# A change to a kernel

A Trainium2 kernel in Tile. Each change is traced through the code before it is run; then its result is given, and at the end why.

## The inputs

From the reference program:

~~~python
D_MODEL = 1024
BATCH = 1
SEQ = 256
DEPTH = 2
GRID_W = 64
CTX_LEN = 256
N_MIXERS = 3
N_MOD = 6
EPS = 1e-6
RET_HEADS = 4
RET_DK = D_MODEL // RET_HEADS
RET_DV = 2 * RET_DK
RET_CHUNK = 128
ROPE_BASE = 10000.0
LRU_WIDTH = (4 * D_MODEL // 3) // 128 * 128
LRU_BLOCKS = 8
LRU_BS = LRU_WIDTH // LRU_BLOCKS
LRU_CONV = 4
LRU_C = 8.0
NA_HEADS = 16
NA_HD = D_MODEL // NA_HEADS
NA_KH = 8
NA_KW = 16
FFN_DIM = (8 * D_MODEL // 3 + 127) // 128 * 128
FFN_CONV = 3
kernel_name = 'hybrid_dit_retention_rglru_natten'
_drawn_inputs = setup_inputs
def setup_inputs(seed: int = 0) -> dict:
    key = jax.random.key(seed)
    ks = iter(jax.random.split(key, 40))
    f32 = jnp.float32
    def nrm(shape, scale):
        return jax.random.normal(next(ks), shape, f32) * scale
    n_ret = len(range(0, DEPTH, N_MIXERS))
    n_lru = len(range(1, DEPTH, N_MIXERS))
    n_na = len(range(2, DEPTH, N_MIXERS))
    ret_logit0 = jnp.asarray(np.log(2.0 ** (5.0 + np.arange(RET_HEADS)) - 1.0), f32)
    a0 = jax.random.uniform(next(ks), (n_lru, 2, LRU_WIDTH), f32, 0.9, 0.999)
    return {
        'x': nrm((BATCH, SEQ, D_MODEL), 1.0),
        'c': nrm((BATCH, D_MODEL), 1.0),
        'ctx': nrm((BATCH, CTX_LEN, D_MODEL), 1.0),
        'c_ctx': nrm((D_MODEL,), 1.0),
        'ada_w': nrm((DEPTH, D_MODEL, N_MOD * D_MODEL), 0.5 * D_MODEL ** -0.5),
        'ada_b': nrm((DEPTH, N_MOD * D_MODEL), 0.02),
        'norm_mix': 1.0 + nrm((DEPTH, D_MODEL), 0.05),
        'norm_ffn': 1.0 + nrm((DEPTH, D_MODEL), 0.05),
        'ffn_w_up': nrm((DEPTH, D_MODEL, 2 * FFN_DIM), D_MODEL ** -0.5),
        'ffn_conv_w': nrm((DEPTH, FFN_CONV, 2 * FFN_DIM), FFN_CONV ** -0.5),
        'ffn_conv_b': nrm((DEPTH, 2 * FFN_DIM), 0.02),
        'ffn_w_down': nrm((DEPTH, FFN_DIM, D_MODEL), FFN_DIM ** -0.5),
        'ret_w_in': nrm((n_ret, D_MODEL, 2 * RET_HEADS * RET_DK + 2 * RET_HEADS * RET_DV), D_MODEL ** -0.5),
        'ret_logit_decay': ret_logit0 + nrm((n_ret, 2, RET_HEADS), 0.1),
        'ret_gn': 1.0 + nrm((n_ret, RET_HEADS * RET_DV), 0.05),
        'ret_w_out': nrm((n_ret, RET_HEADS * RET_DV, D_MODEL), (RET_HEADS * RET_DV) ** -0.5),
        'lru_w_in': nrm((n_lru, D_MODEL, 2 * LRU_WIDTH), D_MODEL ** -0.5),
        'lru_conv_w': nrm((n_lru, LRU_CONV, LRU_WIDTH), LRU_CONV ** -0.5),
        'lru_conv_b': nrm((n_lru, LRU_WIDTH), 0.02),
        'lru_gate_w': nrm((n_lru, 2, 2, LRU_BLOCKS, LRU_BS, LRU_BS), LRU_BS ** -0.5),
        'lru_gate_b': nrm((n_lru, 2, 2, LRU_WIDTH), 0.02),
        'lru_lambda': jnp.log(a0 / (1.0 - a0)),
        'lru_w_out': nrm((n_lru, LRU_WIDTH, D_MODEL), LRU_WIDTH ** -0.5),
        'na_w_qkv': nrm((n_na, D_MODEL, 3 * D_MODEL), D_MODEL ** -0.5),
        'na_rpb': nrm((n_na, NA_HEADS, 2 * NA_KH - 1, 2 * NA_KW - 1), 0.05),
        'na_w_out': nrm((n_na, D_MODEL, D_MODEL), D_MODEL ** -0.5),
        'final_norm': 1.0 + nrm((D_MODEL,), 0.05),
    }
def setup_inputs(seed=0):
    import zlib
    import numpy as np
    out = dict(_drawn_inputs(seed))
    spreads = {}
    factors = {'norm_ffn': 2.691,
     'ffn_conv_b': 6.927,
     'ret_gn': 4.917,
     'lru_conv_b': 3.216,
     'lru_gate_b': 42.801}
    for name, (base, spread) in spreads.items():
        noise = np.random.default_rng([zlib.crc32(name.encode()), seed]).standard_normal(out[name].shape)
        drawn = base * np.exp(spread * noise) if base else spread * noise
        out[name] = __import__('jax').numpy.asarray(drawn.astype(out[name].dtype))
    for name, factor in factors.items():
        out[name] = (out[name] * factor).astype(out[name].dtype)
    return out
~~~

## The kernel

This version passes the check below. Parts that the changes do not touch are left out, as marked.

~~~python
from collections import deque
from contextlib import ExitStack
import concourse.bass as bass
import concourse.tile as tile
from concourse import mybir
F32 = mybir.dt.float32
F32R = mybir.dt.float32r
AF = mybir.ActivationFunctionType
ALU = mybir.AluOpType
P = 128
D = 1024
KD = D // P
NT = 512
NS = 256
HEADS = 4
DV = 512
FF = 2816
FCH = FF // P
FA = FCH // 2
W = 1280
WCH = W // P
LBS = 160
EPS = 1e-6
UNIT = 1024
PIECE = 2048
GRID_W = 64
PAR = {}
NPAR = 0
# ... lines 29 to 34 left out
    NPAR += _w
CST = {}
NCST = 0
for _n, _w in (("ident", 128), ("sel", 24), ("cos", 512), ("sin", 512), ("dist", 384), ("dpos", 384),
               ("dneg", 384)):
    CST[_n] = (NCST, _w)
    NCST += _w
def gate_ks(c):
    base, r = c // 5 * 5, c % 5
    return [base + k for k in range(max(r - 1, 0), min(r + 1, 4) + 1)]
def qk_cols(h):
    return [2 * h, 2 * h + 1, 8 + 2 * h, 8 + 2 * h + 1]
ADA_GROUPS = {"g1": (0, [4, 5]), "f0": (0, [6, 7, 8, 9, 10, 11]), "l1": (1, list(range(11))), "f1": (1, [11])}
LRU_SEQ = [t if len(t) == 1 else (t[0], *map(int, t[1:])) for t in """
x4 y0 y1 x5 g00 g01 x6 g10 g11 s
y2 g20 x7 g21 y3 g30 x8 g31 s
y4 g40 x9 g41 y5 g50 g51 s
y6 g60 y7 g61 g70 g71 s
g80 g81 y8 g90 g91 y9 s""".split()]
def make_plan():
    blocks, marks = [], {}
    def mat(name, ks, cs, kouter=False):
        ks, cs = list(ks), list(cs)
        blocks.extend((name, k, c) for k in ks for c in cs) if kouter else \
            blocks.extend((name, k, c) for c in cs for k in ks)
    def ada(name, at, step=16):
        bs = ADA_GROUPS[name][1]
        for i in range(2 * len(bs)):
            marks.setdefault(at + step * i, []).append((name, i // 2, i % 2))
    marks[0] = [("k", 0, 0)]
    marks[16] = [("k", k, 0) for k in (1, 2)]
    marks[32] = [("k", k, 0) for k in (3, 4, 5)]
    marks[48] = [("k", k, 0) for k in (6, 7)]
    ada("g1", 64)
    ada("f0", 128)
    def out(h):
        mat("ret_out", range(4 * h, 4 * h + 4), range(KD))
    for h in range(HEADS):
        if h == 0:
            mat("ret_in", range(KD), qk_cols(0) + [32, 33], True)
            mat("ret_in", range(KD), [34])
        else:
            mat("ret_in", range(KD), qk_cols(h))
            if h < 3:
                out(h - 1)
            mat("ret_in", range(KD), [32 + 4 * h])
        mat("ret_in", range(KD), range(16 + 4 * h, 20 + 4 * h), True)
        mat("ret_in", range(KD), range(32 + 4 * h + (3 if h == 0 else 1), 36 + 4 * h))
    out(2)
    out(3)
    def ffn(layer):
        up, down = f"up{layer}", f"down{layer}"
        if layer == 0:
            ada("l1", len(blocks) + 16)
        for part in range(2):
            ms = list(range(part * FA, part * FA + FA))
            if part == 0:
                mat(up, range(KD), (0, FCH, 1, 1 + FCH), True)
                ms = ms[2:]
            for m in ms:
                mat(up, range(KD), (m, m + FCH))
            if layer == 0 or part == 1:
                mat(down, range(part * FA, part * FA + FA) if layer == 0 else range(FCH), range(KD))
    ffn(0)
    mat("lru_in", range(KD), range(WCH, WCH + 4), True)
    for kind, *idx in LRU_SEQ:
        if kind == "g":
            for g in range(2):
                mat(f"gate{idx[1]}{g}", gate_ks(idx[0]), [idx[0]])
        elif kind in "xy":
            mat("lru_in", range(KD), [idx[0] + (WCH if kind == "x" else 0)])
    mat("lru_out", range(WCH - 2), range(KD - 1), True)
    mat("lru_out", range(WCH - 2, WCH), range(KD - 1))
    mat("lru_out", range(WCH), [KD - 1])
    p = (len(blocks) + 15) // 16 * 16
    marks[p] = [("f1", 0, i) for i in range(2)]
    ffn(1)
    assert len(blocks) % 8 == 0
    pieces = []
    for i in range(0, len(blocks), 16):
        pieces.extend(("ada",) + m for m in marks.get(i, []))
        pieces.append(("blk", i))
    assert sum(p[0] == "ada" for p in pieces) == 48
    return blocks, pieces
BLOCKS, PIECES = make_plan()
WBUFS = 5
class Net:
    def __init__(self, ctx, tc, wpk, xt, cv, par, cst, out):
        self.tc, self.nc, self.out = tc, tc.nc, out
        self.d_w, self.d_x, self.d_c, self.d_par, self.d_cst = wpk, xt, cv, par, cst
        self.cp = ctx.enter_context(tc.tile_pool(name="cp", bufs=1))
        self.wp = ctx.enter_context(tc.tile_pool(name="wp", bufs=WBUFS))
        self.gp = ctx.enter_context(tc.tile_pool(name="gp", bufs=1))
        self.pp = ctx.enter_context(tc.tile_pool(name="pp", bufs=8, space=bass.MemoryType.PSUM))
        self.nslot = 56
        self.uid = 0
        self.raw, self.units = {}, {}
        self.npiece = self.nunit = self.nlo = self.pos = self.npast = 0
        self.held, self.ahead, self.spread = None, 0, False
        self.piece_of = {p[1] // 16: i for i, p in enumerate(PIECES) if p[0] == "blk"}
        self.bg, self.lagq, self.due, self.now = deque(), deque(), [], 0
        self.ada_ps = {}
    def slot(self, shape=None, dt=F32, name="t"):
        self.uid += 1
        return self.gp.tile(shape or [P, NT], dt, tag="s", name=f"{name}_{self.uid}", bufs=self.nslot)
    def ps(self, shape=None, name="ps"):
        self.uid += 1
        return self.pp.tile(shape or [P, NT], F32, tag="ps", name=f"{name}_{self.uid}")
    def const(self, shape, dt=F32, name="c"):
        self.uid += 1
        return self.cp.tile(shape, dt, tag=f"{name}_{self.uid}", name=f"{name}_{self.uid}")
    def pc(self, name, i=0, n=1):
        o = PAR[name][0] + i
        return self.par[:, o:o + n]
    def cc(self, name, a=0, n=None):
        w = CST[name][1]
        return self.cst[name][:, a:w if n is None else a + n]
    def defer(self, *fns):
        self.bg.extend(fns)
    def after(self, n, fn):
        self.due.append((self.now + n, fn))
    def lag(self, fn):
        self.lagq.append(fn)
        if len(self.lagq) > 1:
            self.lagq.popleft()()
    def sync(self):
        while self.lagq:
            self.lagq.popleft()()
    def tick(self, n=1):
        self.now += 1
        self.sync()
        ready = [f for t, f in self.due if t <= self.now]
        self.due = [(t, f) for t, f in self.due if t > self.now]
        for f in ready:
            f()
        for _ in range(min(n, len(self.bg))):
            self.bg.popleft()()
    def flush(self):
        while self.bg:
            self.bg.popleft()()
        self.sync()
    def load_pieces(self, upto):
        while self.npiece <= min(upto, len(PIECES) - 1):
            i = self.npiece
            if PIECES[i][:2] == ("ada", "k"):
                self.raw[i] = [self.slot(name="ak") for _ in range(4)]
                for j, r in enumerate(self.raw[i]):
                    self.nc.sync.dma_start(r, self.d_w[i, :, j * NT:(j + 1) * NT])
                self.npiece += 1
                continue
            n = PIECE if PIECES[i][0] == "ada" else min(PIECE, (len(BLOCKS) - PIECES[i][1]) * P)
            r = self.wp.tile([P, PIECE], F32, tag="raw", name=f"raw{i}", bufs=4)
            self.nc.sync.dma_start(r[:, :n], self.d_w[i, :, :n])
            self.raw[i] = r
            self.npiece += 1
    def prep_units(self, upto):
        first = (self.pos - 1) // 8 if self.held is None else self.held // 8
        last = min(len(BLOCKS) // 8 - 1, max(first, 0) + WBUFS - 1)
        while self.nunit <= min(upto + 1, last):
            u = self.nunit
            pi = self.piece_of[u // 2]
            self.pass_ada(pi)
            self.load_pieces(pi + 1)
            r = self.raw[pi][:, (u % 2) * UNIT:(u % 2 + 1) * UNIT]
            hi = self.wp.tile([P, UNIT], F32R, tag="whi", name=f"whi{u}")
            if self.spread and u % 3 == 1:
                self.nc.gpsimd.tensor_copy(hi, r)
            else:
                self.nc.scalar.copy(hi, r)
            self.units[u] = (r, hi)
            self.nunit += 1
        while self.nlo <= min(upto, last):
            r, hi = self.units[self.nlo]
            lo = self.wp.tile([P, UNIT], F32R, tag="wlo", name=f"wlo{self.nlo}")
# ... lines 209 to 211 left out
    def blk(self, key, n=1):
        b = self.pos
        for q in range(n):
            assert BLOCKS[b + q] == (key[0], key[1], key[2] + q), (BLOCKS[b + q], key)
        self.pos += n
        u = b // 8
        self.prep_units(u + self.ahead)
        hi, lo = self.units[u]
        o = (b % 8) * P
        return hi[:, o:o + n * P], lo[:, o:o + n * P]
    def mm3(self, ps, w, x, start, stop):
        mm = self.nc.tensor.matmul
        mm(ps, w[0], x[0], start=start, stop=False)
        mm(ps, w[0], x[1], start=False, stop=False)
        mm(ps, w[1], x[0], start=False, stop=stop)
    def gemm(self, name, ks, c, rhs, n):
        ps = self.ps()
        ws = {}
        for part in range(len(rhs(ks[0]))):
            for i, k in enumerate(ks):
                if part == 0:
                    ws[k] = self.blk((name, k, c))
                o, x = rhs(k)[part]
                self.mm3(ps[:, o:o + x[0].shape[-1]], ws[k], x, i == 0, i == len(ks) - 1)
        return ps
    def blocks(self, name, ks, cs, kouter=False):
        ks, cs = list(ks), list(cs)
        self.held = self.pos
        return [(k, c) for k in ks for c in cs] if kouter else [(k, c) for c in cs for k in ks]
    def split(self, src, hi, lo):
        self.nc.scalar.copy(hi, src)
        self.lag(lambda: self.nc.vector.tensor_tensor(lo, src, hi.bitcast(F32), ALU.subtract))
    def pass_ada(self, pi):
        while self.npast < pi:
            p = PIECES[self.npast]
            if p[0] == "ada" and p[1] not in ("k", "f1"):
                self.ada_piece(self.npast)
            self.npast += 1
    def ada_piece(self, pi):
        _, name, i, half = PIECES[pi]
        layer, bs = ADA_GROUPS[name]
        self.load_pieces(pi + 1)
        r = self.raw[pi]
        first, last = (i, half) == (0, 0), (i, half) == (len(bs) - 1, 1)
        if first:
            self.ada_ps[name] = self.ps(name="ada")
        ps = self.ada_ps[name]
        for j in range(4):
            k = half * 4 + j
            self.nc.tensor.matmul(ps[32 * j:32 * j + 32, :], self.strip[:, k, 30 - 2 * i:62 - 2 * i],
                                  r[:, j * 512:(j + 1) * 512], start=first, stop=last,
                                  tile_position=(0, 32 * j))
        if last:
            rows = self.slot(name="adarow")
            def down():
                self.nc.scalar.copy(rows, ps)
            def up():
                p2 = self.ps([P, 4, 24], name="adat")
                for q in range(4):
                    self.nc.tensor.matmul(p2[:, q, :], rows[:, q * P:(q + 1) * P], self.cc("sel"),
                                          start=True, stop=True)
                for i, b in enumerate(bs):
                    for s in range(2):
                        self.nc.vector.tensor_tensor(self.mod[layer][:, 4 * b:4 * b + 4, s], p2[:, :, 2 * i + s],
                                                     self.pc("ada_b", 48 * layer + 4 * b, 4), ALU.add)
            self.after(1, down)
            self.after(3, up)
    def ada_k(self, k):
        nc = self.nc
        r = self.raw[PIECES.index(("ada", "k", k, 0))]
        ps = self.ps(name="adak")
        for t in range(KD):
            j = t % 4
            nc.tensor.matmul(ps[32 * j:32 * j + 32, :2 * P], self.strip[:, t, 30:62],
                             r[t // 2][:, t % 2 * 2 * P:(t % 2 + 1) * 2 * P], start=t < 4, stop=t >= 4, tile_position=(0, 32 * j))
        rows = self.slot([P, 2 * P], name="krow")
        nc.scalar.copy(rows, ps[:, :2 * P])
        return rows
    def ada_k2(self, k, rows, a):
        nc = self.nc
        p2 = self.ps([P, 4], name="adat")
        for q in range(2):
            nc.tensor.matmul(p2[:, 2 * q:2 * q + 2], rows[:, q * P:(q + 1) * P], self.cc("sel", 0, 2),
                             start=True, stop=True)
        for q in range(2):
            f = 8 * q + k
            nc.vector.tensor_scalar(self.mod[0][:, f, :], p2[:, 2 * q:2 * q + 2], self.pc("ada_b", f), None, ALU.add)
        self.make_amul(a, 0, "norm_mix", k, k + 1)
    def stats_begin(self):
        self.acc, self.pend = {}, {}
    def stats_add(self, k, s):
        nc = self.nc
        sq = self.slot([P, NS], name="sq")
        nc.scalar.activation(sq, self.xs(k, s), AF.Square)
        if s not in self.acc:
            self.acc[s] = sq
        elif k == KD - 1:
            self.pend[s] = sq
        else:
            nc.gpsimd.tensor_tensor(self.acc[s], self.acc[s], sq, ALU.add)
    def stats_mm(self, s):
        ps = self.ps(name="st")[:, :NS]
        self.nc.tensor.matmul(ps, self.ones_d, self.acc[s], start=True, stop=False)
        self.nc.tensor.matmul(ps, self.ones_d, self.pend[s], start=False, stop=True)
        return self.rstd_of(ps, NS)
    def rstd_of(self, ps, n):
        nc = self.nc
        sd = self.slot([P, n], name="sd")
        nc.scalar.activation(sd, ps, AF.Sqrt, bias=self.eps)
        rs = self.slot([P, n], name="rstd")
        nc.vector.reciprocal(rs, sd)
        return rs
    def make_amul(self, a, layer, which, k0=0, k1=KD):
        p = 1 if which == "norm_mix" else 4
        for s in range(2):
            self.nc.vector.scalar_tensor_tensor(
                a[:, k0:k1, s], self.mod[layer][:, 8 * p + k0:8 * p + k1, s], 1.0,
                self.pc(which, 8 * layer + k0, k1 - k0), ALU.add, ALU.mult)
        return a
    def hchunk(self, layer, which, a, rs, k, s, hi, lo):
        nc = self.nc
        p = 0 if which == "norm_mix" else 3
        t = self.slot([P, NS], name="ht")
        sh = self.mod[layer][:, 8 * p + k, s:s + 1]
        nc.vector.scalar_tensor_tensor(t, self.xs(k, s), a[:, k, s:s + 1], rs, ALU.mult, ALU.mult)
        nc.scalar.activation(hi, t, AF.Identity, bias=sh)
        self.lag(lambda: nc.vector.scalar_tensor_tensor(lo, t, sh, hi.bitcast(F32), ALU.add, ALU.subtract))
    def hwide(self, k, hl):
        if k not in hl:
            hl[k] = (self.slot(dt=F32R, name="hhi"), self.slot(dt=F32R, name="hlo"))
        return hl[k]
    def residual(self, src, layer, p, m, s):
        xx = self.xs(m, s)
        self.nc.vector.scalar_tensor_tensor(xx, src, self.mod[layer][:, 8 * p + m, s:s + 1], xx, ALU.mult, ALU.add)
    def xs(self, k, s):
        return self.x[s][k // 2][:, k % 2, :]
    def softplus_neg(self, v, n, name):
        nc = self.nc
        ab, e, z, w, acc, r = (self.const([P, n], name=f"{name}{i}") for i in range(6))
        ts, tt = nc.vector.tensor_scalar, nc.vector.tensor_tensor
        steps = [
            lambda: nc.scalar.activation(ab, v, AF.Abs),
            lambda: nc.scalar.activation(e, ab, AF.Exp, scale=-1.0),
            lambda: ts(z, e, 2.0, None, ALU.add),
            lambda: nc.vector.reciprocal(w, z),
            lambda: tt(z, e, w, ALU.mult),
            lambda: tt(w, z, z, ALU.mult),
            lambda: ts(acc, w, 2.0 / 15, 2.0 / 13, ALU.mult, ALU.add),
        ]
        for c in (11, 9, 7, 5, 3, 1):
            steps.append(lambda: tt(acc, acc, w, ALU.mult))
            steps.append(lambda c=c: ts(acc, acc, 2.0 / c, None, ALU.add))
        steps += [
            lambda: tt(acc, acc, z, ALU.mult),
            lambda: ts(r, v, -1.0, 0.0, ALU.mult, ALU.max),
            lambda: tt(acc, acc, r, ALU.add),
        ]
        return acc, steps
    def setup(self):
        nc = self.nc
        cv = self.const([P, KD, 2], name="cv")
        nc.sync.dma_start(cv, self.d_c)
        self.x = [[], []]
        for s in range(2):
            for k in range(4):
                t = self.const([P, 2, NS], name="x") if s else self.slot([P, 2, NS], name="xc")
                nc.sync.dma_start(t, self.d_x[:, 2 * k:2 * k + 2, s * NS:(s + 1) * NS])
                self.x[s].append(t)
        self.par = self.const([P, NPAR], name="par")
        nc.sync.dma_start(self.par[:, :112], self.d_par[:, :112])
        self.cst = {}
        self.load_const("sel")
        self.load_pieces(1)
        nc.sync.dma_start(self.par[:, 112:], self.d_par[:, 112:])
        self.load_pieces(10)
        self.mod = [self.const([P, 48, 2], name="mod") for _ in range(2)]
        self.ones_d = self.const([P, P], name="ones_d")
        nc.gpsimd.memset(self.ones_d, 1.0 / D)
        self.ones_v = self.const([P, P], name="ones_v")
        nc.gpsimd.memset(self.ones_v, 1.0 / DV)
        self.wide = self.slot(name="wide")
        nc.gpsimd.memset(self.wide, 0.0)
        self.eps = self.const([P, 1], name="eps")
        nc.gpsimd.memset(self.eps, EPS)
        self.strip = self.const([P, KD, 62], name="strip")
        nc.gpsimd.memset(self.strip, 0.0)
        nc.scalar.activation(self.strip[:, :, 30:32], cv, AF.Silu)
    def load_const(self, *names):
        for name in names:
            o, w = CST[name]
            self.cst[name] = self.slot([P, w], name="cst") if w > P else self.const([P, w], name="cst")
            self.nc.sync.dma_start(self.cst[name], self.d_cst[:, o:o + w])
    def setup_small(self):
        ts = self.nc.vector.tensor_scalar
        sp, steps = self.softplus_neg(self.pc("lam", 0, 28), 28, "sp")
        self.sp2 = self.const([P, 20], name="sp2")
        self.sp4 = self.const([P, 20], name="sp4")
        self.lg = self.const([P, 8], name="lg")
        self.lg256 = self.const([P, 8], name="lg256")
        self.nlg = sp[:, 20:28]
        self.gbh = self.const([P, 40], name="gbh")
        return deque(steps + [
            lambda: ts(self.sp2, sp[:, 0:20], 2.0, None, ALU.mult),
            lambda: ts(self.sp4, sp[:, 0:20], -4.0, None, ALU.mult),
# ... lines 416 to 419 left out
    def start(self, a, hl):
        nc = self.nc
        accs, rs = [], []
        def squares(s):
            acc = None
            for k in range(4):
                sq = self.slot([P, 2, NS], name="sq0")
                nc.scalar.activation(sq, self.x[s][k], AF.Square)
                if acc is None:
                    acc = sq
                else:
                    nc.vector.tensor_tensor(acc, acc, sq, ALU.add)
            accs.append(acc)
        def scale(s):
            ps = self.ps(name="st")[:, :NS]
            for j in range(2):
                nc.tensor.matmul(ps, self.ones_d, accs[s][:, j, :], start=j == 0, stop=j == 1)
            rs.append(self.rstd_of(ps, NS))
        def warm(n):
            ps = self.ps(name="warm")
            for _ in range(n):
                nc.tensor.matmul(ps, self.ones_d, self.wide, start=True, stop=True)
        def chunk(k):
            rows = self.ada_k(k)
            def rest():
                self.ada_k2(k, rows, a)
                hi, lo = self.hwide(k, hl)
                for s in range(2):
                    self.hchunk(0, "norm_mix", a, rs[s], k, s, hi[:, s * NS:(s + 1) * NS], lo[:, s * NS:(s + 1) * NS])
            return rest
# ... lines 450 to 544 left out
    def ret_v(self, h, hl):
# ... lines 546 to 558 left out
        for t in range(4):
            m = self.gp.tile([P, 1], F32, tag="vm", name=f"vm{h}{t}", bufs=4)
# ... lines 561 to 571 left out
    def ret_g(self, h, hl, c):
        ps = self.gemm("ret_in", range(KD), 32 + 4 * h + c, lambda k: [(0, hl[k])], NT)
        self.tick()
        self.silu_g(ps)
    def silu_g(self, ps):
        t = self.slot(name="sg")
        self.nc.scalar.activation(t, ps, AF.Silu)
        self.sg.append(t)
    def ret_av(self):
        nc = self.nc
        self.sync()
        self.av, self.avsg = [], self.sg
        acc = None
        for c in range(4):
            ps = self.ps(name="av")
            for j in range(4):
                self.mm3(ps if j < 2 else ps[:, NS:], [t[:, c * P:(c + 1) * P] for t in self.vs[j]], self.pr[j],
                         j == 0, j == 3)
            self.av.append(ps)
            sq = self.slot(name="gsq")
            nc.scalar.activation(sq, ps, AF.Square)
            if acc is None:
                acc = sq
            else:
                nc.vector.tensor_tensor(acc, acc, sq, ALU.add)
        self.gacc = acc
    def ret_stats(self):
        ps = self.ps(name="gst")
        self.nc.tensor.matmul(ps, self.ones_v, self.gacc, start=True, stop=True)
        self.grs = self.rstd_of(ps, NT)
    def ret_z(self, h):
        nc = self.nc
        zs, av, sg, rs = [], self.av, self.avsg, self.grs
        def first(c):
            t = self.slot(name="zt")
            nc.vector.scalar_tensor_tensor(t, av[c], self.pc("gn", 4 * h + c), rs, ALU.mult, ALU.mult)
            nc.vector.tensor_tensor(t, t, sg[c], ALU.mult)
            hi = self.slot(dt=F32R, name="zhi")
            lo = self.slot(dt=F32R, name="zlo")
            return t, hi, lo
        def step(c):
            if c:
                t, hi, lo = prev.pop()
                self.split(t, hi, lo)
                zs.append((hi, lo))
            if c < 4:
                prev.append(first(c))
        prev = []
        self.defer(*[lambda c=c: step(c) for c in range(5)])
        return zs
    def ret_out(self, h, zs):
        for m in range(KD):
            ps = self.gemm("ret_out", range(4 * h, 4 * h + 4), m, lambda k: [(0, zs[k - 4 * h])], NT)
            self.tick()
            for s in range(2):
                self.residual(ps[:, s * NS:(s + 1) * NS], 0, 2, m, s)
    def staged_out(self, name, ks, ms, rhs, layer, p, nxt):
        ks, ms = list(ks), list(ms)
        self.held = self.pos
        ws = {}
        todo = deque()
        for s in range(2):
            sl = slice(s * NS, (s + 1) * NS)
            for i, m in enumerate(ms):
                ps = self.ps()
                for j, k in enumerate(ks):
                    if s == 0:
                        ws[k, m] = self.blk((name, k, m))
                    else:
                        self.held = self.hpos[k, m]
                        self.prep_units(self.pos // 8 + 1)
                    if s == 0:
                        self.hpos[k, m] = self.pos - 1
                    self.mm3(ps[:, :NS], ws[k, m], [t[:, sl] for t in rhs(k)], j == 0, j == len(ks) - 1)
                    if s and todo and (j * 2 + 1) % len(ks) < 2:
                        todo.popleft()()
                self.residual(ps[:, :NS], layer, p, m, s)
                self.stats_add(m, s)
            if s == 0:
                todo.extend(nxt(0))
        self.held = None
        while todo:
            todo.popleft()()
        self.sync()
        return nxt(1)
    def staged_in(self, name, cs, hl, todo):
        cs, todo = list(cs), deque(todo)
        pss = [self.ps() for _ in cs]
        ws = {}
        self.held = self.pos
        for s in range(2):
            for k in range(KD):
                for j, c in enumerate(cs):
                    if s == 0:
                        ws[k, c] = self.blk((name, k, c))
                        self.hpos[k, c] = self.pos - 1
                    else:
                        self.held = self.hpos[k, c]
                        self.prep_units(self.pos // 8 + 1)
                    x = hl(k, s)
                    self.mm3(pss[j][:, s * NS:(s + 1) * NS], ws[k, c], x, k == 0, k == KD - 1)
                if s == 0 and k > 1:
                    for _ in range(1 if k == 2 else 2):
                        if todo:
# ... lines 676 to 682 left out
    def norm_steps(self, layer, which, a, s, dst):
        rs = []
        def chunk(k):
            hi, lo = dst(k, s)
            self.hchunk(layer, which, a, rs[0], k, s, hi, lo)
        return [lambda: rs.append(self.stats_mm(s))] + [lambda k=k: chunk(k) for k in range(KD)]
    def retention(self):
        self.hpos = {}
        self.setup()
        a = self.const([P, KD, 2], name="amul")
        hl = {}
        pss = self.start(a, hl)
        zs = None
        for h in range(HEADS):
# ... lines 697 to 703 left out
            else:
                qk = []
                for j, c in enumerate(qk_cols(h)):
                    ps = self.gemm("ret_in", range(KD), c, lambda k: [(0, hl[k])], NT)
                    if h == 1 and j == 0:
                        self.ret_stats()
                        zs = self.ret_z(0)
                    self.tick(2)
                    qk.append(self.rope_split(ps, j % 2))
                self.flush()
                if h < 3:
# ... lines 715 to 729 left out
                self.ret_v(h, hl)
                self.ret_g(h, hl, 1)
                self.ret_av()
                self.ret_g(h, hl, 2)
                if h < 3:
                    self.decay(h + 1)
            if h:
                self.ret_stats()
                self.ret_g(h, hl, 3)
                zs = self.ret_z(h)
        self.ret_out(2, zprev)
        self.flush()
        self.stats_begin()
        a = self.make_amul(self.const([P, KD, 2], name="amul"), 0, "norm_ffn")
        for m in range(2):
            ps = self.gemm("ret_out", range(12, 16), m, lambda k: [(0, zs[k - 12])], NT)
            for s in range(2):
                self.residual(ps[:, s * NS:(s + 1) * NS], 0, 2, m, s)
                self.stats_add(m, s)
        self.hl = {}
        dst = lambda k, s: [t[:, s * NS:(s + 1) * NS] for t in self.hwide(k, self.hl)]
        return self.staged_out("ret_out", range(12, 16), range(2, KD), lambda k: zs[k - 12], 0, 2,
                               lambda s: self.norm_steps(0, "norm_ffn", a, s, dst))
    def conv3(self, ps, layer, f, ns):
        nc = self.nc
        n = ns * NS
        w = lambda t: self.pc("fcw", (layer * 3 + t) * 44 + f)
        acc = self.slot([P, n], name="cv")
        nc.scalar.activation(acc, ps[:, :n], AF.Identity, scale=w(1), bias=self.pc("fcb", layer * 44 + f))
        p3 = ps[:, :n].rearrange("p (s n) -> p s n", s=ns)
        a3 = acc.rearrange("p (s n) -> p s n", s=ns)
        nc.vector.scalar_tensor_tensor(a3[:, :, 1:], p3[:, :, :NS - 1], w(0), a3[:, :, 1:], ALU.mult, ALU.add)
        nc.vector.scalar_tensor_tensor(a3[:, :, :NS - 1], p3[:, :, 1:], w(2), a3[:, :, :NS - 1], ALU.mult, ALU.add)
        return acc
    def act(self, layer, m, g, psv, ns):
# ... lines 765 to 768 left out
        nc.vector.tensor_tensor(g, g, v, ALU.mult)
        def last():
            if ns == 2:
                hi, lo = self.slot(dt=F32R, name="fzhi"), self.slot(dt=F32R, name="fzlo")
            else:
                t = self.slot([P, 2, NS], dt=F32R, name="fz")
                hi, lo = t[:, 0, :], t[:, 1, :]
            self.split(g, hi, lo)
            self.zs[m] = (hi, lo)
        self.defer(last)
    def ffn_up(self, layer, m, rhs, ns):
        up = f"up{layer}"
        psg = self.gemm(up, range(KD), m, rhs, ns * NS)
        self.tick()
        g = self.conv3(psg, layer, m, ns)
        psv = self.gemm(up, range(KD), m + FCH, rhs, ns * NS)
        self.tick()
        self.act(layer, m, g, psv, ns)
    def ffn0(self, todo):
# ... lines 788 to 796 left out
        for part in range(2):
            ks = range(part * FA, part * FA + FA)
            for m in ks:
                if m >= 2:
                    self.ffn_up(0, m, rhs, 2)
            self.flush()
            if part == 0:
                for c in range(KD):
                    ps = self.gemm("down0", ks, c, zr, NT)
                    self.tick()
                    for s in range(2):
                        self.residual(ps[:, s * NS:(s + 1) * NS], 0, 5, c, s)
            else:
                self.stats_begin()
                a = self.make_amul(self.const([P, KD, 2], name="amul"), 1, "norm_mix")
                for c in range(6):
                    ps = self.gemm("down0", ks, c, zr, NT)
                    self.tick()
                    for s in range(2):
                        self.residual(ps[:, s * NS:(s + 1) * NS], 0, 5, c, s)
                        self.stats_add(c, s)
                self.hx = {}
                def dst(k, s):
                    t = self.slot([P, 2, NS], dt=F32R, name="hx")
                    self.hx[k, s] = (t[:, 0, :], t[:, 1, :])
                    return self.hx[k, s]
                return self.staged_out("down0", ks, range(6, KD), lambda k: self.zs[k], 0, 5,
                                       lambda s: self.norm_steps(1, "norm_mix", a, s, dst))
    def ffn1(self):
        self.zs = {}
        a = self.make_amul(self.const([P, KD, 2], name="amul"), 1, "norm_ffn")
        hl = {}
        def dst(k, s):
            t = self.slot([P, 2, NS], dt=F32R, name="hx")
            hl[k] = (t[:, 0, :], t[:, 1, :])
            return hl[k]
        todo = deque(self.norm_steps(1, "norm_ffn", a, 1, dst))
        todo.popleft()()
        todo.popleft()()
        cs = (0, FCH, 1, 1 + FCH)
        pss = [self.ps() for _ in cs]
        for k in range(KD):
            if todo:
                todo.popleft()()
            if k == KD - 1:
                self.sync()
            for j, c in enumerate(cs):
                self.mm3(pss[j][:, :NS], self.blk(("up1", k, c)), hl[k], k == 0, k == KD - 1)
        for m in range(2):
            g = self.conv3(pss[2 * m], 1, m, 1)
            self.act(1, m, g, pss[2 * m + 1], 1)
        rhs = lambda k: [(0, hl[k])]
        for m in range(2, FCH):
            self.ffn_up(1, m, rhs, 1)
        self.flush()
        self.stats_begin()
        for c in range(KD):
            ps = self.gemm("down1", range(FCH), c, lambda k: [(0, self.zs[k])], NS)
            self.residual(ps[:, :NS], 1, 5, c, 1)
            self.stats_add(c, 1)
    def xbr(self, c, ps):
        nc = self.nc
        w = lambda t: self.pc("lcw", t * WCH + c)
        acc = self.slot(name="xc")
        nc.scalar.activation(acc, ps, AF.Identity, scale=w(2), bias=self.pc("lcb", c))
        p3 = ps.rearrange("p (s n) -> p s n", s=2)
        a3 = acc.rearrange("p (s n) -> p s n", s=2)
        for t, sh in ((1, 1), (0, 2)):
            nc.vector.scalar_tensor_tensor(a3[:, :, sh:], p3[:, :, :NS - sh], w(t), a3[:, :, sh:],
                                           ALU.mult, ALU.add)
        nc.vector.scalar_tensor_tensor(a3[:, :, :NS - 1], p3[:, :, 1:], w(3), a3[:, :, :NS - 1],
                                       ALU.mult, ALU.add)
        hi = self.slot(dt=F32R, name="xhi")
        lo = self.slot(dt=F32R, name="xlo")
# ... lines 871 to 889 left out
    def scan(self, d, a, u, s):
        nc = self.nc
        nc.vector.scalar_tensor_tensor(s, a, 1.0, s, ALU.add, ALU.mult)
        nc.vector.tensor_tensor(u, u, s, ALU.mult)
        if d == 0:
            nc.vector.tensor_tensor_scan(u, a, u, 0.0, ALU.mult, ALU.add)
        else:
            r = lambda t, a0: t[:, a0:a0 + NS][:, ::-1]
            nc.vector.tensor_tensor_scan(r(u, 0), r(a, 0), r(u, 0), 0.0, ALU.mult, ALU.add)
            nc.vector.tensor_tensor_scan(r(u, NS), r(a, NS), r(u, NS), u[:, 0:1], ALU.mult, ALU.add)
    def lru(self, todo):
# ... lines 901 to 909 left out
        def one(c, d, a, u, s):
# ... lines 911 to 913 left out
            else:
                z = self.slot([P, NS], name="lz")
                nc.vector.tensor_tensor(z, hs[c][:, NS:], u[:, NS:], ALU.add)
                nc.vector.tensor_tensor(z, z, gy[c], ALU.mult)
                zz = self.slot([P, 2, NS], dt=F32R, name="lzz")
                def last():
                    self.split(z, zz[:, 0, :], zz[:, 1, :])
                    zs[c] = (zz[:, 0, :], zz[:, 1, :])
                self.bg.insert(min(1, len(self.bg)), last)
        for kind, *idx in LRU_SEQ:
            if kind == "x":
                c = idx[0]
                ps = self.gemm("lru_in", range(KD), WCH + c, lambda k: [(0, hx[k, 0]), (NS, hx[k, 1])], NT)
                self.tick()
                self.xbr(c, ps)
            elif kind == "y":
                c = idx[0]
                ps = self.gemm("lru_in", range(KD), c, lambda k: [(0, hx[k, 1])], NS)
                self.tick()
                y = self.slot([P, NS], name="gy")
                nc.scalar.copy(y, ps[:, :NS])
                gy[c] = y
                ys.append(y)
            elif kind == "g":
                parts.append((*idx,) + self.gates(*idx))
            else:
                for q in parts:
# ... lines 941 to 948 left out
        for k in range(WCH - 2):
            while k not in zs:
                self.tick()
            for m in range(KD - 1):
                self.mm3(pss[m][:, :NS], self.blk(("lru_out", k, m)), zs[k], k == 0, False)
            self.tick()
        self.flush()
        for m in range(KD):
            if m < KD - 1:
                for k in (WCH - 2, WCH - 1):
                    self.mm3(pss[m][:, :NS], self.blk(("lru_out", k, m)), zs[k], False, k == WCH - 1)
                ps = pss[m]
            else:
                ps = self.gemm("lru_out", range(WCH), m, lambda k: [(0, zs[k])], NS)
            self.residual(ps[:, :NS], 1, 2, m, 1)
            self.stats_add(m, 1)
        for i, p in enumerate(PIECES):
            if p[:2] == ("ada", "f1"):
                self.ada_piece(i)
    def finish(self):
        nc = self.nc
        rs = self.stats_mm(1)
        for k in range(KD):
            o = self.slot([P, NS], name="o")
            nc.vector.scalar_tensor_tensor(o, self.xs(k, 1), self.pc("final_norm", k), rs, ALU.mult, ALU.mult)
            nc.sync.dma_start(self.out[k], o)
    def run(self):
        with self.tc.manual_schedule():
            self.lru(self.ffn0(self.retention()))
            self.ffn1()
            self.finish()
def shape_constants():
    import numpy as np
    half = D // HEADS // 2
    freqs = np.float32(10000.0) ** (-np.arange(0, half, 2, dtype=np.float32) / np.float32(half))
    t = np.arange(NS)
    cst = np.zeros((P, NCST), np.float32)
    def put(name, a):
        o, w = CST[name]
        cst[:, o:o + w] = a
    cos, sin = [], []
    for pos in (t // GRID_W, t % GRID_W):
        ang = freqs[:, None] * pos.astype(np.float32)[None, :]
        cos.append(np.concatenate([np.cos(ang), np.cos(ang)], 0))
        sin.append(np.concatenate([np.sin(ang), -np.sin(ang)], 0))
    put("cos", np.concatenate(cos, 1))
    put("sin", np.concatenate(sin, 1))
# ... lines 996 to 1005 left out
def pack(inputs):
# ... lines 1007 to 1011 left out
    for l in range(2):
        mats[f"up{l}"] = a["ffn_w_up"][l]
        mats[f"down{l}"] = a["ffn_w_down"][l]
    for d in range(2):
        for g in range(2):
# ... lines 1017 to 1038 left out
    def put(name, v):
        o, w = PAR[name]
        par[:, o:o + w] = np.reshape(v, (w, P)).T
# ... lines 1042 to 1055 left out
def build(nc, arrays):
    args = [nc.dram_tensor(n, v.shape, mybir.dt.from_np(v.dtype), kind="ExternalInput").ap()
            for n, v in arrays.items()]
    out = nc.dram_tensor("out", (KD, P, NS), F32, kind="ExternalOutput").ap()
    with tile.TileContext(nc) as tc:
        with ExitStack() as ctx:
            Net(ctx, tc, *args, out).run()
def kernel(**inputs):
    import numpy as np
    import concourse.bacc as bacc
    from concourse.bass_utils import run_bass_kernel_spmd
    arrays = pack(inputs)
    nc = bacc.Bacc("TRN2", target_bir_lowering=False, num_devices=1)
    build(nc, arrays)
    r = run_bass_kernel_spmd(nc, [arrays], core_ids=[0])
    o = r.results[0]["out"]
    return np.ascontiguousarray(o.reshape(D, NS).T).reshape(1, NS, D)
~~~

## The check

Each version is built for the chip and then run in the instruction-level simulator with its race detector on. The run must end, and the outputs must be finite and agree with the reference within bounds. A version can fail by a data race, a semaphore race, a deadlock, NaN or inf, wrong values, a read of memory that it has not written, or a refusal by the build. The simulator fills memory that was never written with NaN and refuses most reads of bytes that still belong to an earlier tile. Tile gives a tile its slot at its first write; tiles of one tag take their slots in the order in which the code first writes them, while other ready work may be reordered; a deadlock over slots is found when the kernel is built.

## Change 1, to the kernel above

~~~diff
--- before.py
+++ after.py
@@ -44,7 +44,8 @@
     return [base + k for k in range(max(r - 1, 0), min(r + 1, 4) + 1)]
 def qk_cols(h):
     return [2 * h, 2 * h + 1, 8 + 2 * h, 8 + 2 * h + 1]
-ADA_GROUPS = {"g1": (0, [4, 5]), "f0": (0, [6, 7, 8, 9, 10, 11]), "l1": (1, list(range(11))), "f1": (1, [11])}
+ADA_GROUPS = {"g1": (0, [4, 5]), "f0": (0, [6, 7, 8, 9, 10, 11]), "l1": (1, [0, 1, 2, 3, 4, 5]),
+              "f1": (1, [6, 7, 8, 9, 10, 11])}
 LRU_SEQ = [t if len(t) == 1 else (t[0], *map(int, t[1:])) for t in """
 x4 y0 y1 x5 g00 g01 x6 g10 g11 s
 y2 g20 x7 g21 y3 g30 x8 g31 s
@@ -60,13 +61,13 @@
     def ada(name, at, step=16):
         bs = ADA_GROUPS[name][1]
         for i in range(2 * len(bs)):
-            marks.setdefault(at + step * i, []).append((name, i // 2, i % 2))
+            marks.setdefault((at + step * i) // 16 * 16, []).append((name, i // 2, i % 2))
     marks[0] = [("k", 0, 0)]
     marks[16] = [("k", k, 0) for k in (1, 2)]
     marks[32] = [("k", k, 0) for k in (3, 4, 5)]
     marks[48] = [("k", k, 0) for k in (6, 7)]
-    ada("g1", 64)
-    ada("f0", 128)
+    ada("g1", 64, 24)
+    ada("f0", 160, 24)
     def out(h):
         mat("ret_out", range(4 * h, 4 * h + 4), range(KD))
     for h in range(HEADS):
@@ -85,7 +86,8 @@
     def ffn(layer):
         up, down = f"up{layer}", f"down{layer}"
         if layer == 0:
-            ada("l1", len(blocks) + 16)
+            ada("l1", len(blocks) + 64, 16)
+            ada("f1", len(blocks) + 256, 16)
         for part in range(2):
             ms = list(range(part * FA, part * FA + FA))
             if part == 0:
@@ -106,8 +108,6 @@
     mat("lru_out", range(WCH - 2), range(KD - 1), True)
     mat("lru_out", range(WCH - 2, WCH), range(KD - 1))
     mat("lru_out", range(WCH), [KD - 1])
-    p = (len(blocks) + 15) // 16 * 16
-    marks[p] = [("f1", 0, i) for i in range(2)]
     ffn(1)
     assert len(blocks) % 8 == 0
     pieces = []
@@ -133,7 +133,8 @@
         self.held, self.ahead, self.spread = None, 0, False
         self.piece_of = {p[1] // 16: i for i, p in enumerate(PIECES) if p[0] == "blk"}
         self.bg, self.lagq, self.due, self.now = deque(), deque(), [], 0
-        self.ada_ps = {}
+        self.ada_ps, self.ada_acc, self.adaq, self.ada_rate = {}, {}, deque(), 4
+        self.ada_done = set()
     def slot(self, shape=None, dt=F32, name="t"):
         self.uid += 1
         return self.gp.tile(shape or [P, NT], dt, tag="s", name=f"{name}_{self.uid}", bufs=self.nslot)
@@ -167,6 +168,8 @@
         self.due = [(t, f) for t, f in self.due if t > self.now]
         for f in ready:
             f()
+        for _ in range(min(self.ada_rate, len(self.adaq))):
+            self.adaq.popleft()[1]()
         for _ in range(min(n, len(self.bg))):
             self.bg.popleft()()
     def flush(self):
@@ -182,6 +185,8 @@
                     self.nc.sync.dma_start(r, self.d_w[i, :, j * NT:(j + 1) * NT])
                 self.npiece += 1
                 continue
+            while self.adaq and self.adaq[0][0] <= i - 4:
+                self.adaq.popleft()[1]()
             n = PIECE if PIECES[i][0] == "ada" else min(PIECE, (len(BLOCKS) - PIECES[i][1]) * P)
             r = self.wp.tile([P, PIECE], F32, tag="raw", name=f"raw{i}", bufs=4)
             self.nc.sync.dma_start(r[:, :n], self.d_w[i, :, :n])
@@ -244,7 +249,7 @@
     def pass_ada(self, pi):
         while self.npast < pi:
             p = PIECES[self.npast]
-            if p[0] == "ada" and p[1] not in ("k", "f1"):
+            if p[0] == "ada" and p[1] != "k":
                 self.ada_piece(self.npast)
             self.npast += 1
     def ada_piece(self, pi):
@@ -252,20 +257,37 @@
         layer, bs = ADA_GROUPS[name]
         self.load_pieces(pi + 1)
         r = self.raw[pi]
+        nc = self.nc
         first, last = (i, half) == (0, 0), (i, half) == (len(bs) - 1, 1)
         if first:
             self.ada_ps[name] = self.ps(name="ada")
         ps = self.ada_ps[name]
-        for j in range(4):
-            k = half * 4 + j
-            self.nc.tensor.matmul(ps[32 * j:32 * j + 32, :], self.strip[:, k, 30 - 2 * i:62 - 2 * i],
-                                  r[:, j * 512:(j + 1) * 512], start=first, stop=last,
-                                  tile_position=(0, 32 * j))
+        if half == 0:
+            self.ada_acc[pi] = [self.slot(name="ada") for _ in range(2)]
+        acc = self.ada_acc[pi - half] if half == 0 else self.ada_acc[self.ada_prev]
+        self.ada_prev = pi
+        def product(s, j):
+            w, cs = r[:, j * 512:(j + 1) * 512], self.strip[:, half * 4 + j, 30 + s:31 + s]
+            if (half, j) == (0, 0):
+                nc.scalar.mul(acc[s], w, cs)
+            else:
+                t = self.slot(name="adap")
+                nc.scalar.mul(t, w, cs)
+                nc.gpsimd.tensor_tensor(acc[s], acc[s], t, ALU.add)
+        self.adaq.extend((pi, lambda s=s, j=j: product(s, j)) for j in range(4) for s in range(2))
+        def total():
+            for s in range(2):
+                j = (2 * i + s) % 4
+                nc.tensor.matmul(ps[32 * j:32 * j + 32, :], self.onehot[:, 30 - 2 * i - s:62 - 2 * i - s], acc[s],
+                                 start=i < 2, stop=i >= len(bs) - 2, tile_position=(0, 32 * j))
+        if half:
+            self.adaq.append((pi, lambda: self.after(2, total)))
         if last:
             rows = self.slot(name="adarow")
             def down():
                 self.nc.scalar.copy(rows, ps)
             def up():
+                self.ada_done.add(name)
                 p2 = self.ps([P, 4, 24], name="adat")
                 for q in range(4):
                     self.nc.tensor.matmul(p2[:, q, :], rows[:, q * P:(q + 1) * P], self.cc("sel"),
@@ -274,8 +296,11 @@
                     for s in range(2):
                         self.nc.vector.tensor_tensor(self.mod[layer][:, 4 * b:4 * b + 4, s], p2[:, :, 2 * i + s],
                                                      self.pc("ada_b", 48 * layer + 4 * b, 4), ALU.add)
-            self.after(1, down)
-            self.after(3, up)
+            self.adaq.append((pi, lambda: (self.after(3, down), self.after(5, up))))
+    def need(self, name):
+        while name not in self.ada_done:
+            print("NEED", name, len(self.adaq), self.due, self.pos)
+            self.tick()
     def ada_k(self, k):
         nc = self.nc
         r = self.raw[PIECES.index(("ada", "k", k, 0))]
@@ -393,6 +418,9 @@
         nc.gpsimd.memset(self.wide, 0.0)
         self.eps = self.const([P, 1], name="eps")
         nc.gpsimd.memset(self.eps, EPS)
+        self.onehot = self.const([P, 62], name="onehot")
+        nc.gpsimd.memset(self.onehot, 0.0)
+        nc.gpsimd.memset(self.onehot[:, 30:31], 1.0)
         self.strip = self.const([P, KD, 62], name="strip")
         nc.gpsimd.memset(self.strip, 0.0)
         nc.scalar.activation(self.strip[:, :, 30:32], cv, AF.Silu)
@@ -620,6 +648,7 @@
         self.defer(*[lambda c=c: step(c) for c in range(5)])
         return zs
     def ret_out(self, h, zs):
+        self.need("g1")
         for m in range(KD):
             ps = self.gemm("ret_out", range(4 * h, 4 * h + 4), m, lambda k: [(0, zs[k - 4 * h])], NT)
             self.tick()
@@ -739,6 +768,7 @@
                 zs = self.ret_z(h)
         self.ret_out(2, zprev)
         self.flush()
+        self.need("f0")
         self.stats_begin()
         a = self.make_amul(self.const([P, KD, 2], name="amul"), 0, "norm_ffn")
         for m in range(2):
@@ -807,6 +837,7 @@
                     for s in range(2):
                         self.residual(ps[:, s * NS:(s + 1) * NS], 0, 5, c, s)
             else:
+                self.need("l1")
                 self.stats_begin()
                 a = self.make_amul(self.const([P, KD, 2], name="amul"), 1, "norm_mix")
                 for c in range(6):
@@ -824,6 +855,7 @@
                                        lambda s: self.norm_steps(1, "norm_mix", a, s, dst))
     def ffn1(self):
         self.zs = {}
+        self.need("f1")
         a = self.make_amul(self.const([P, KD, 2], name="amul"), 1, "norm_ffn")
         hl = {}
         def dst(k, s):
@@ -962,9 +994,6 @@
                 ps = self.gemm("lru_out", range(WCH), m, lambda k: [(0, zs[k])], NS)
             self.residual(ps[:, :NS], 1, 2, m, 1)
             self.stats_add(m, 1)
-        for i, p in enumerate(PIECES):
-            if p[:2] == ("ada", "f1"):
-                self.ada_piece(i)
     def finish(self):
         nc = self.nc
         rs = self.stats_mm(1)
~~~

### Trace

1. Hunks in order.
- `ADA_GROUPS`: `l1` takes blocks 0..5 and `f1` takes 6..11 of layer 1.
- `ada`: marks are rounded down to a multiple of 16. `g1` starts at 64 and `f0` at 160, both with step 24. `l1` starts at +64 and `f1` at +256. The old `f1` mark goes.
- `__init__`: `ada_acc`, `adaq`, `ada_rate` 4, `ada_done`.
- `tick`: pops up to four `adaq` entries.
- `load_pieces`: drains entries with index at most `i - 4` before tile `raw{i}`.
- `pass_ada`: also handles `f1`.
- `ada_piece`: ACT products and GpSimd sums in tag `s`, then one-hot matmuls into the `ada` PSUM tile.
- `need`: ticks until a group is done. Four callers.
- `setup`: the `onehot` constant. `lru`: the final `f1` loop goes.

2. Piece plan. Counts are 8 `k` + 4 + 12 + 12 + 12 = 48, which the assert wants. `g1` marks are 64, 80, 112, 128. `f0` marks are 160, 176, 208, ... , 416 (424 rounded down). Retention has 512 blocks (96 + 128 + 128 + 96 + 32 + 32), so `l1` marks run 576..752 and `f1` marks 768..944. No two pieces of `g1`, `f0`, `l1` and `f1` share a mark and these groups do not interleave. All marks lie below the end of `ffn(0)` at 512 + 528 = 1040. `pack`, which lays out the data, is partly left out and is not guessed at.

3. Which accumulator does the second half use? `acc = ... if half == 0 else self.ada_acc[self.ada_prev]`. Halves come consecutively and groups never interleave, so `ada_prev` is the index of the matching half 0. `acc` is captured per call, so delayed lambdas keep the right pair. Closed.

4. Arithmetic. `product(s, j)` scales `r[:, j*512:(j+1)*512]` by `strip[:, half*4+j, 30+s:31+s]`, which is a [P,1] column of silu(c). The first product (half 0, j 0) writes `acc[s]`; the other seven add through `t`. The lambda binds `s` and `j`. So `acc[s]` holds, per partition, the sum over all eight contraction chunks, and the partition sum remains.
`onehot` is 1 only in column 30. Slice `30-2i-s` puts that at local column 2i+s: i=0,s=0 gives 30:62; i=2,s=1 gives 25:57, local 5; i=5,s=1 gives 19:51, local 11. Each output row 32j+2i+s receives the partition sum, other rows of that quadrant receive zero. `sel` previously combined the four groups at equal local row, which is how the passing code needed it, so one group holding the value and three holding zero gives the same total.

5. PSUM flags. j = (2i+s)%4: i=0 uses quadrants 0,1; i=1 uses 2,3; i=2 uses 0,1 again. `start=i < 2` is therefore the first write of each quadrant exactly once, over 32 full rows and 512 columns. The Trainium skill's PSUM page says `first_mm` clears the bank on only the quadrants written, so a start on quadrant 2 does not lose quadrant 0's partial sums. `stop=i >= len-2` hits i=4,5, or i=0,1 for `g1`, where every matmul group is both start and stop. All 128 rows are written before `down` reads.

6. Order of deferred work. The `total` entry follows its piece's products in `adaq`. It does `after(2, total)`. The last entry does `after(3, down)` and `after(5, up)` at the same or a later `now`. Worked case: both popped at now=N give N+2, N+3, N+5. If a tick boundary falls between, `down` moves later still. Forced pops in `load_pieces` use the same `now`, so the order stands. `due` is reassigned before `f()` runs, so additions made later are not lost.

7. Does a delayed product read a raw tile already replaced? Tag `raw` has 4 buffers. From piece 11 on every piece uses `raw`, so with `raw{i-4}` to `raw{i-1}` still live `raw{i}` has to wait for a slot. The drain condition is `adaq[0][0] <= i - 4`, and `adaq` is in increasing piece order. Could `raw{pi+4}` be loaded before `ada_piece(pi)` queues? `prep_units` calls `pass_ada(pi)` before `load_pieces(pi + 1)`, and `setup` loads only to 10, while the first such piece is 12. The drain closes this.

8. Can `need` spin for ever? It ticks but loads nothing, so the group's pieces must already be passed.
- `g1`: the plan puts `out(0)` after 96 + 32 = 128 blocks. Its last piece is at mark 128. At block 120, u=15; `prep_units(u + self.ahead)` prepares at least up to unit 16, whose piece is the block at 128, so `pass_ada` has passed the ada piece before it. With `held` None, `last` is 19. The queue then drains in a few ticks.
- `f0`: last mark 416 against position 480.
- `l1`: 752 against 512 + 264 + 176 = 952.
- `f1`: 944, passed long before `ffn1`.
All terminate. The `print` has no effect on the kernel.

9. Are modulations read before written? `residual(..., 0, 2, ...)` reads entries 16..23 of layer 0, blocks 4,5 = `g1`, needed in `ret_out`. `norm_ffn` of layer 0 and p=5 use blocks 6..11 = `f0`, needed before `make_amul`. Layer 1 p 0,1,2 use blocks 0..5 = `l1`, needed before `make_amul`, and the `lru` residual with p=2 follows it. Layer 1 p 3,4,5 use 6..11 = `f1`, needed at the top of `ffn1`. The early calls of `ret_out` in `retention` are in left-out lines.

10. Operands. `nc.scalar.mul` takes SBUF fp32 and a [P,1] column; the Trainium skill's ScalarE page gives scale as an immediate or a per-partition pointer operand. The GpSimd add touches SBUF only. The total matmul is fp32 with K=128, M=32, N=512, one bank, column tile 32j matching the output's start partition. `onehot` is filled by two GpSimd memsets whose overlap Tile orders. It adds 248 bytes; that growth is small.

11. Slot pressure on tag `s` (56). New live tiles: two `acc` per ada block, at most about two pairs across a handover, and transient `t`, each released after the GpSimd add that directly follows it. So about five to seven slots more than before. In `ffn0` the printed load is `hl` 16, `zs` 22, context x 4, and a handful of temporaries, about 47; the addition still fits. In retention the printed tiles include `hl` 16, context x 4, wide constants up to 5, v pairs 8, gates 4, squares 2 and the `zhi`/`zlo` pairs of `ret_z`, before what `decay` and `ret_scores` hold. The total cannot be formed, since those bodies are left out. It remains the open point.

12. PSUM pressure. The `ada` tile now takes its bank at the first `total` rather than at the first piece, and frees at `down`. The earlier version held `f0` from 128 to 304, across all of head 1's v and av phases; the new one holds it from about 180 into head 3, the same single bank beside the same four `av` tiles. `l1` and `f1` each hold one bank through up and down gemms, which need one or two. In `ffn1` `need("f1")` precedes the four `pss`.

13. Removed `f1` loop. It issued the pieces at the end of `lru`; `pass_ada` now issues them in `ffn0`, and `PIECES` order matches the sync queue's load order.

14. Weighing. Arithmetic, flags, raw reuse and termination all close on printed lines. The riskiest new access is the delayed `product` read of `raw`, closed by `while self.adaq and self.adaq[0][0] <= i - 4`. The residual risk is a slot deadlock in retention at 56 slots, which the printed lines do not establish. The forecast is that the version passes.

Verdict before the run: it passes the check (chance of passing: 69 in 100).

### Result

The version passed the check.

## Why change 1 passed

A near version read memory that it had not written, or went out of bounds:

~~~text
RuntimeError: Attempt to read data for sbuf tensor mod_44_162 (id: 52) accessed memory that's uninitialized
~~~

From that version to this one:

~~~diff
--- before.py
+++ after.py
@@ -135,4 +135,5 @@
         self.bg, self.lagq, self.due, self.now = deque(), deque(), [], 0
         self.ada_ps, self.ada_acc, self.adaq, self.ada_rate = {}, {}, deque(), 4
+        self.ada_done = set()
     def slot(self, shape=None, dt=F32, name="t"):
         self.uid += 1
@@ -287,4 +288,5 @@
                 self.nc.scalar.copy(rows, ps)
             def up():
+                self.ada_done.add(name)
                 p2 = self.ps([P, 4, 24], name="adat")
                 for q in range(4):
@@ -296,4 +298,8 @@
                                                      self.pc("ada_b", 48 * layer + 4 * b, 4), ALU.add)
             self.adaq.append((pi, lambda: (self.after(3, down), self.after(5, up))))
+    def need(self, name):
+        while name not in self.ada_done:
+            print("NEED", name, len(self.adaq), self.due, self.pos)
+            self.tick()
     def ada_k(self, k):
         nc = self.nc
@@ -643,4 +649,5 @@
         return zs
     def ret_out(self, h, zs):
+        self.need("g1")
         for m in range(KD):
             ps = self.gemm("ret_out", range(4 * h, 4 * h + 4), m, lambda k: [(0, zs[k - 4 * h])], NT)
@@ -762,4 +769,5 @@
         self.ret_out(2, zprev)
         self.flush()
+        self.need("f0")
         self.stats_begin()
         a = self.make_amul(self.const([P, KD, 2], name="amul"), 0, "norm_ffn")
@@ -830,4 +838,5 @@
                         self.residual(ps[:, s * NS:(s + 1) * NS], 0, 5, c, s)
             else:
+                self.need("l1")
                 self.stats_begin()
                 a = self.make_amul(self.const([P, KD, 2], name="amul"), 1, "norm_mix")
@@ -847,4 +856,5 @@
     def ffn1(self):
         self.zs = {}
+        self.need("f1")
         a = self.make_amul(self.const([P, KD, 2], name="amul"), 1, "norm_ffn")
         hl = {}
~~~

The place most likely to break was the moment at which a modulation is read. The change moves the adaptive products into `adaq`, popped four per `tick`, and the write of `self.mod[layer]` sits in `up`, which runs only by `self.after(5, up)` once the queue reaches that entry. A consumer traced earlier in program order would read `mod` before any instruction writes it.

`need` keeps this right: `while name not in self.ada_done:` ticks until `up` has run. `self.ada_done.add(name)` stands first in `up`, but `up` issues all its writes in the same call, so when `need` returns they precede the consumer. The four calls stand at the top of `ret_out`, and before the printed `make_amul` calls in `retention`, `ffn0` and `ffn1`.

The near version lacks the set, `need` and its calls, and stopped with `mod_44_162` "uninitialized". Two tiles are named `mod`; counting `self.uid` through `setup` gives 44 to the first, `self.mod[0]`, while the message does not say which reader it was. The repair adds only the wait, so the reader is a consumer of `g1` or `f0`, the groups of layer 0, whose `up` had not yet run. The rule, that a read must follow a write of those bytes, comes from the check and the message.

On a chip. No chip run of this version is shown, and a pass in the simulator leaves that open.

The trace in hindsight. The forecast was right. Step 9 decided it, with step 8 showing that the wait ends: group by group it puts `need` before the first printed reader. Step 7 closes the delayed reads of `raw`, though the last step ranks that access riskiest, above the `mod` reads that actually broke.

In step 4, "other rows of that quadrant receive zero" is meant for each matmul: a later one adds zero to those rows, so they keep their earlier sums.

Steps 11 and 12 rested on left-out bodies and estimates; the pass settles the slot doubt for the build.

To carry over. When a change turns an immediate write into work popped from a queue by later ticks, check for each reader that the queue is forced to the write first, and that the forcing loop can end.
